# A change to a kernel

A Trainium2 kernel in raw Bass. Each change is traced through the code before it is run; then its result is given, and at the end why.

## The inputs

From the reference program:

~~~python
D_MODEL = 1024
BATCH = 1
SEQ = 256
DEPTH = 1
HEAD_DIM = 64
A_Q_HEADS = 8
A_KV_HEADS = 2
A_WINDOW = 128
B_GROUPS = ((128, 1), (512, 4), (2048, 16))
B_HEADS_PER_GROUP = 8
A_WIDTH = A_Q_HEADS * HEAD_DIM
B_WIDTH = B_HEADS_PER_GROUP * HEAD_DIM
N_BRANCHES = 2
N_BUCKETS = 32
MAX_DISTANCE = 1024
REL_HEADS = A_Q_HEADS + len(B_GROUPS) * B_HEADS_PER_GROUP
PROJ_SIZES = (A_WIDTH, A_KV_HEADS * HEAD_DIM, A_KV_HEADS * HEAD_DIM,
              len(B_GROUPS) * B_WIDTH, len(B_GROUPS) * B_WIDTH, len(B_GROUPS) * B_WIDTH,
              A_WIDTH, B_WIDTH, N_BRANCHES * D_MODEL)
IN_WIDTH = sum(PROJ_SIZES)
EPS = 1e-6
NEG_INF = -1e30
DEPTH_2 = 2
BRANCH_W = D_MODEL // 2
N_BRANCH = 3
NSA_HEADS = 8
NSA_GROUPS = 2
NSA_HPG = NSA_HEADS // NSA_GROUPS
NSA_DH = BRANCH_W // NSA_HEADS
NSA_KV = NSA_GROUPS * NSA_DH
CMP_BLOCK = 32
CMP_STRIDE = 16
CMP_HIDDEN = 2 * NSA_DH
SEL_BLOCK = 64
SEL_TOPK = 8
WINDOW = 512
Q_BLOCK = 128
RET_HEADS = 4
RET_DK = RET_DV // 2
def setup_inputs(seed=0):
    out = dict(first_inputs(seed))
    for name, value in second_inputs(seed + 1).items():
        if name != "x":
            out[name + "_2"] = value
    return out
def setup_inputs(seed=0):
    import zlib
    import numpy as np
    out = dict(_drawn_inputs(seed))
    spreads = {}
    factors = {'norm_gain': 8.0,
     'q_norm_a': 8.0,
     'k_norm_a': 8.0,
     'q_norm_b': 8.0,
     'k_norm_b': 8.0,
     'sink_a': 8.0,
     'b_merge': 8.0,
     'cmp_pe_k_2': 29.328,
     'ret_gn_2': 23.12,
     'conv_b_2': 162.706,
     'conv_ln_b_2': 51.696,
     'rel_table_2': 8.0,
     'norm_mix_2': 8.0,
     'cmp_w1_k_2': 8.0,
     'cmp_w2_k_2': 8.0,
     'cmp_pe_v_2': 8.0,
     'cmp_w1_v_2': 8.0,
     'cmp_w2_v_2': 8.0,
     'conv_w_2': 5.464,
     'conv_ln_g_2': 50.353,
     'norm_mlp_2': 8.0}
    for name, (base, spread) in spreads.items():
        noise = np.random.default_rng([zlib.crc32(name.encode()), seed]).standard_normal(out[name].shape)
        drawn = base * np.exp(spread * noise) if base else spread * noise
        out[name] = jnp.asarray(drawn.astype(out[name].dtype))
    for name, factor in factors.items():
        out[name] = (out[name] * factor).astype(out[name].dtype)
    return out
~~~

## The kernel

This version passes the check below. Parts that the changes do not touch are left out, as marked.

~~~python
from contextlib import ExitStack
import itertools
import numpy as np
import concourse.bass as bass
from concourse import mybir
F32 = mybir.dt.float32
F32R = mybir.dt.float32r
ALU = mybir.AluOpType
ACT = mybir.ActivationFunctionType
AX = mybir.AxisListType
P = 128
TOKENS, D = 256, 1024
NB = TOKENS // P
KC = D // P
HD = 64
H = 8
HALF = 4 * 512
PAIRS = [0, 4, 1, 5, 2, 6, 3, 7]
SLOTS = 6
HI_SLOTS = 3
EPS = 1e-6
MASKED = -1e30
LAYERS = 2
GROUPS = ((128, 1), (512, 4), (2048, 16))
N_CMP, CMP_STRIDE, CMP_LEN = 15, 16, 32
# ... lines 26 to 28 left out
TOEP = 3 * P
RUN = 2 * P
A_BIAS, B_BIAS = 2 * 3 * P, 5 * P
GELU_C, GELU_A = 0.7978845608028654, 0.044715
PAR_SIZES = dict(mlp=KC, gn=4, ln_g=4, ln_b=4, conv_b=4, conv_w=4 * TAPS, pe=32, w2k=P, w2v=HD)
PAR_AT, PAR = {}, 0
# ... lines 35 to 38 left out
FIRST = 20
FIRST_PANELS = ["qa", "kava", "qb0", "qb1", "qb2", "kb0", "kb1", "kb2", "vb0", "ga", "vb1", "vb2", "gb",
                "mg0", "mg1", "mg2", "mg3", "br00", "br01", "br10", "br11", "wo0", "wo1"]
NORMED = ["qa", "kava", "qb0", "qb1", "qb2", "kb0", "kb1", "kb2"]
# ... lines 43 to 45 left out
FIRST_WIDE = ["vb1", "vb2", "gb", "mg0", "mg1", "mg2", "mg3"]
LAYER_WIDE = ["qkr", "vr", "mg0", "mg1", "mg2", "mg3", "mg4", "mg5"]
# ... lines 48 to 62 left out
FIRST_HALVES = halves_of(FIRST_PANELS, ())
LAYER_HALVES = halves_of(LAYER_PANELS, ())
N_HALVES = len(LAYER_HALVES)
BY_TRANSFER = [f"{p}/1" for p in LAYER_WIDE[2:]]
BY_COLUMNS = ("cb", "ca", "k4", "q", *[f"ff{i}" for i in range(FF_PANELS)])
def transposed(name):
    return [f"{name}{b}" for b in range(NB)]
def by_columns(name):
    return [f"{name}{b}{i}" for i in range(2) for b in range(NB)]
def units_first():
    return [("A", h, 1) for h in PAIRS] + [("B", h, 2) for h in range(H)]
# ... lines 74 to 86 left out
    plan = {(p, s): [] for p in panels for s in range(KC)}
# ... lines 88 to 121 left out
FIRST_PLAN = make_plan(FIRST_WIDE, first_slots())
# ... lines 123 to 127 left out
def plan_tiles(plan, units):
    out = []
    for steps in plan.values():
        for e, u, *g in steps:
            if e == "S":
                out += [score_tile(units[2 * u + i], g[0]) for i in range(2)]
            elif e == "T":
                out += [f"T{units[u][0]}{units[u][1]}{g}" for g in range(units[u][2])]
            elif e in ("R0", "R2"):
                out += [e, f"R{int(e[1]) + 1}"]
            elif e == "g":
                out.append(f"g{u}")
            elif e in ("rot", "oR", "cv", "cz"):
                out += transposed(e)
# ... lines 142 to 149 stand in the diff
def last_half(name, p, halves):
    i = [h for h, _ in halves].index(name)
    return p.startswith("cmpH") or all(q != p for _, q in halves[i + 1:])
def used_before(name, halves):
# ... lines 154 to 159 stand in the diff
        self.before = before or [0] * buffers
        self.at, count = {}, list(self.before)
        start = sum(self.before)
        for i, n in enumerate(names):
# ... lines 164 to 166 left out
        self.after = count
        self.each = [c - b for c, b in zip(count, self.before)]
class Part:
    def __init__(self, tiles, panels, halves, high, names, l):
        self.turns = dict(tile=tiles, panel=panels, half=halves, high=high)
        self.halves = names
        self.l = l
    def turn(self, kind, name):
        t = self.turns[kind]
        b, before = t.at[name]
        return b, before if self.l is None else self.l * t.each[b] + before
# ... lines 178 to 192 left out
    at, end = {}, 0
    for name, size in sizes:
        at[name] = (end, end + size)
        end += size
    return at, end
AREA_1, END_1 = area_map([
    ("kbT", 3072), ("qbT", 3072), ("qaT", 1024), ("kaT", 256), ("va", 256), ("vb", 3072), ("sgb", 1024),
    ("mgt", 4096), ("L", 4 * 1024), ("PT", 2 * 1024), ("E", 2 * 2 * TOEP)])
# ... lines 201 to 206 left out
    at = AREA_2[name][0] + skip
# ... lines 208 to 219 left out
LOW_OF_BRANCH = (AREA_2["yc"], AREA_2["brT_lo"], within("L", 0, 1024))
# ... lines 221 to 226 left out
def block_kernel(nc, a, out):
    ctx = ExitStack()
    with ctx:
        def sb(name, *shape):
            return ctx.enter_context(nc.sbuf_tensor(name, [P, *shape], F32))
        def sem(name):
            return ctx.enter_context(nc.semaphore(name))
# ... lines 234 to 237 left out
        ring, ring_lo = both_types("ring", SLOTS + HI_SLOTS, HALF)
        hT = ctx.enter_context(nc.sbuf_tensor("hT", [P, 2, KC, TOKENS], F32R))
        hT_hi, hT_lo = hT[:, 0], hT[:, 1]
        x = sb("x", NB, D)
        tok = sb("tok", NB, D)
        ident = sb("ident", P)
        rope = sb("rope", NB, 2, HD // 2)
        par = sb("par", PAR)
        first = sb("first", FIRST)
        cw = sb("cw", 4, TAPS)
        fold = sb("fold", 2 * N_CMP)
        lnh = sb("lnh", 3, 4)
        stat = sb("stat", 256)
# ... lines 251 to 253 left out
        panel = [ctx.enter_context(nc.psum_tensor(f"panel{i}", [P, 2, 512], F32)) for i in range(2)]
        heads_out = ctx.enter_context(nc.psum_tensor("heads_out", [P, 2, TOKENS], F32))
# ... lines 256 to 258 left out
        def backwards(start, n, step=1, end=TOEP):
# ... lines 260 to 262 left out
        def one(name):
            if name == "sga":
                return decay[:, :, :].rearrange("p h t -> p (h t)")
            s, e = AREA_1[name]
            return area[:, s:e]
# ... lines 268 to 270 left out
        def parts(name, at, n):
            s = name[0] + at
            return area_r[:, s:s + n]
# ... lines 274 to 293 left out
        coef = stat[:, 190:222].rearrange("p (b u) -> p b u", b=2)
        zero = stat[:, 222:223]
        low = stat[:, 223:224]
        rstd_sq = st(232, 2)
        ss_last = st(238, 2)
# ... lines 299 to 305 stand in the diff
        first_high = sem("high_part_of_first_chunks_ready")
        first_low = sem("low_part_of_first_chunks_ready")
        par_loaded = sem("layer_parameters_loaded")
        bmerge_loaded = sem("merge_bias_loaded")
        gain_loaded = sem("norm_gain_loaded")
        x_high = sem("operand_high_part_ready")
        En_loaded = sem("layer_bias_loaded")
        E_loaded = [sem(f"head_bias{i}_loaded") for i in range(2)]
        E_used = sem("head_bias_used")
        half_loaded = [sem(f"half{i}_loaded") for i in range(SLOTS)]
        half_used = sem("half_used")
        high_ready = sem("high_part_ready")
        low_ready = sem("low_part_ready")
        negated = sem("negated_high_part_ready")
        low_added = [sem(f"low_part_of_slot{i}_added") for i in range(SLOTS)]
# ... lines 321 to 326 left out
        pad_ready = sem("constant_fill_ready")
# ... lines 328 to 391 left out
        part_1 = Part(TILES_1, PANELS_1, HALVES_1, HIGH_1, FIRST_HALVES, None)
        def layer(l):
            return Part(TILES_2, PANELS_2, HALVES_2, HIGH_2, LAYER_HALVES, l)
        def count(part, first_block, each, n):
            return n if part.l is None else part.l * each + (first_block + n)
# ... lines 397 to 402 left out
        def wait_used(eng, part, name):
# ... lines 404 to 408 left out
            else:
                n = used_before(name, part.halves)
                eng.wait_ge(half_used, count(part, PER["half_used"][0], PER["half_used"][1], n + 1))
        def width_of(name):
            return 4 * 280 if name.startswith("vsg") else 4 * 256 if name.startswith("kava") else HALF
        def places(part, n):
            if n < len(part.halves):
                name = part.halves[n][0]
                slot, before = part.turn("half", name)
                return name, slot, before, part.turns["high"].at[name][0]
            name = LAYER_HALVES[n - len(part.halves)][0]
            slot, before = HALVES_2.at[name]
# ... lines 421 to 425 left out
        def round_half(act, part, n):
            if past_end(part, n):
                return
            name, slot, before, hi = places(part, n)
            if n >= HI_SLOTS:
# ... lines 431 to 440 stand in the diff
        def by_transfer(part, n):
            if part.l is None:
                return n >= len(part.halves) and LAYER_HALVES[n - len(part.halves)][0] in BY_TRANSFER
            return LAYER_HALVES[n % N_HALVES][0] in BY_TRANSFER
        def lows_by_vector(part, n):
            if part.l is None:
                return min(n + 1, len(FIRST_HALVES)) + sum(h not in BY_TRANSFER for h, _ in LAYER_HALVES[:max(0, n + 1 - len(FIRST_HALVES))])
            done = sum(h not in BY_TRANSFER for h, _ in LAYER_HALVES[:n + 1]) + sum(h not in BY_TRANSFER for h, _ in LAYER_HALVES[:max(0, n + 1 - N_HALVES)])
            return len(FIRST_HALVES) + part.l * len(BY_VECTOR) + done
        def index_of(part, half):
            return [h for h, _ in part.halves].index(half)
        def round_after(act, part, *used):
            for half in used:
                round_half(act, part, index_of(part, half) + HI_SLOTS)
        def low_half(g, part, n):
            if past_end(part, n):
                return
            name, slot, _, hi = places(part, n)
# ... lines 459 to 474 stand in the diff
            return t[:, 4 * i:4 * i + 4, :].rearrange("p k (i b s) -> p k b i s", b=NB, s=2)[:, :, b]
        def first_branch_parts(t):
            if t == 0:
                return (parts(AREA_1["qaT"], 0, 1024).rearrange("p (c t) -> p c t", c=4),
# ... lines 479 to 485 left out
        def tile_of(eng, part, name):
            return tile[wait_done(eng, tile_done, part, "tile", name)]
        def panel_of(eng, part, name):
            return panel[wait_done(eng, panel_done, part, "panel", name)]
        def tile_sem(part, name):
            return tile_evicted[part.turn("tile", name)[0]]
# ... lines 492 to 504 left out
        def normalise_first(g, p):
# ... lines 506 to 520 left out
            else:
                unit = L[:, 2 * p % 4]
                g.tensor_tensor(unit, unit, c[:, :, 0:1].broadcast_to([P, NB, 2 * TOKENS]), ALU.mult).then_inc(scaled, 1)
        def normalise_layer(g, l, p):
# ... lines 525 to 532 left out
            g.tensor_tensor(spans[:, :, 1:3], c[:, 1].unsqueeze(2).broadcast_to([P, 2, 2]), gate[:, 1].unsqueeze(2).broadcast_to([P, 2, 2]),
                            ALU.mult).then_inc(pool_step, 1)
            g.wait_ge(pool_step, next(pool_steps))
            pair = two("L").rearrange("p (s j t) -> p s j t", s=4, t=P)[:, 2 * p % 4:2 * p % 4 + 2]
# ... lines 537 to 545 stand in the diff
                if i >= SLOTS:
                    wait_used(sp, part, part.halves[i - SLOTS][0])
                w = width_of(name)
                sp.dma_start(ring[:, slot, 0:w], source[:, 0:w]).then_inc(half_loaded[slot], 16)
            def load_first(i):
                name = FIRST_HALVES[i][0]
                load_half(part_1, name, a["w_first"][i])
# ... lines 553 to 559 stand in the diff
            for i in range(SLOTS, 20):
                load_first(i)
            Es = one("E").rearrange("p (s j) -> p s j", s=2)
            def load_bias(n):
                if n >= 2:
                    sp.wait_ge(E_used, n - 1)
                if n < 4:
                    sp.dma_start(Es[:, n % 2, 0:A_BIAS], a["first_bias"][n]).then_inc(E_loaded[n % 2], 16)
                else:
                    sp.dma_start(Es[:, n % 2, 0:B_BIAS], a["second_bias"][n - 4]).then_inc(E_loaded[n % 2], 16)
# ... lines 570 to 619 left out
            for b in range(NB):
                for c, ready in enumerate((result_high, result_ready)):
                    cs = slice(c * 512, (c + 1) * 512)
                    sp.wait_ge(ready, b + 1)
                    sp.dma_start(out.rearrange("(b p) d -> b p d", p=P)[b][:, cs], tok[:, b, cs]).then_inc(stored, 16)
            sp.wait_ge(stored, 64)
            sp.wait_ge(par_loaded, 16 * LAYERS)
            for s in range(SLOTS):
                sp.wait_ge(half_loaded[s], 16 * (HALVES_2.after[s] + (LAYERS - 1) * HALVES_2.each[s]))
        @block.tensor
        def _(pe):
# ... lines 631 to 635 left out
            def panel_for(part, name):
                b, before = part.turn("panel", name)
                if part.l is not None or before:
                    pe.wait_ge(panel_evicted[b], before * 2)
                return panel[b], panel_done[b]
            def wait_evicted(part, name):
                b, before = part.turn("tile", name)
                pe.wait_ge(tile_evicted[b], before + 1)
            def tile_after(part, name, names):
                for n in names:
                    if part.turn("tile", n)[0] != part.turn("tile", name)[0]:
# ... lines 647 to 655 stand in the diff
                    pe.wait_ge(low_ready, lows_by_vector(part, index_of(part, name)))
                return parts_of(part, name)
            def parts_of(part, name):
                return ring_lo[:, SLOTS + part.turn("high", name)[0], :], ring_lo[:, part.turn("half", name)[0], :]
            def both_parts(part, name):
                wait_parts(part, name)
                low, high = part.turn("half", name)[0], SLOTS + part.turn("high", name)[0]
                return ring_lo[:, low:high + 1:high - low, :]
            def rows_out(part, name, of, halves, width=512, plan=None, step=None, ready=None, after={}, by_block=False):
                ps, done = panel_for(part, name)
# ... lines 666 to 677 stand in the diff
                                          stop=False)
                        def low_weights(k, b):
                            return pe.matmul(ps[:, b, 0:width], of[0][:, 4 * i + k, b * P:(b + 1) * P], lo[:, k, :], start=False,
                                             stop=(i == len(halves) - 1 and k == 3))
                        for quarter in range(4):
# ... lines 683 to 685 left out
                            elif quarter == 2:
                                for b in range(NB):
                                    high_weights(3, b)
                                wait_parts(part, half)
                                for b in range(NB):
                                    low_weights(0, b)
                            else:
                                for k in range(1, 4):
                                    for b in range(NB):
                                        mm = low_weights(k, b)
                                mm.then_inc(done if i == len(halves) - 1 else half_used, 1)
# ... lines 697 to 702 left out
                    if by_block and i == len(halves) - 1:
                        wait_parts(part, half)
                        for b in range(NB):
                            for k in range(4):
                                high, low = (t[:, 4 * i + k, b * P:(b + 1) * P] for t in of)
                                pe.matmul(ps[:, b, 0:width], high, hi[:, k, :], start=False, stop=False)
                                pe.matmul(ps[:, b, 0:width], high, lo[:, k, :], start=False, stop=False)
# ... lines 710 to 733 stand in the diff
                    hi, lo = (w.rearrange("p (k n) -> p k n", k=KC) for w in wait_parts(part, f"{name}/{i}"))
                    for m in range(2):
                        cols, to = slice(m * P, (m + 1) * P), ps[:, i, m * TOKENS:(m + 1) * TOKENS]
                        for k in range(KC):
                            pe.matmul(to, hi[:, k, cols], hT_hi[:, k, :], start=(k == 0), stop=False)
                            pe.matmul(to, hi[:, k, cols], hT_lo[:, k, :], start=False, stop=False)
                            mm = pe.matmul(to, lo[:, k, cols], hT_hi[:, k, :], start=False, stop=(k == KC - 1))
                    mm.then_inc(half_used if i == 0 else done, 1)
            def wide_columns_out(part, i, groups=1, before_last=None, after={}):
                n = KC // groups
                for group in range(groups):
                    if group:
                        before_last()
                    for j in range(2):
                        name = f"ff{i}{j}"
                        if group == 0:
                            ps, done = panel_for(part, name)
                        else:
                            b, _ = part.turn("panel", name)
                            ps, done = panel[b], panel_done[b]
                        hi, lo = (w.rearrange("p (k n) -> p k n", k=KC) for w in wait_parts(part, f"ff{i}/{j}"))
# ... lines 755 to 767 left out
            def turn(part, name, source, n=4, rows=P):
                ps, done = tile_for(part, name)
                for i in range(n):
                    mm = pe.transpose(ps[0:rows, i * P:(i + 1) * P], source(i), ident[:, :])
                mm.then_inc(done, 1)
            def turn_columns(part, name, rows, i, ready, base):
                pe.wait_ge(ready, base + (i + 1))
                for b in range(NB):
                    turn(part, f"{name}{b}{i}", lambda c: rows[:, b, (4 * i + c) * P:(4 * i + c + 1) * P])
            def columns_ready(part, name, i):
                for b in range(NB):
                    wait_evicted(part, f"{name}{b}{i}")
            def project_merged(part, branch, of, last_chunk, base):
                rows_out(part, branch, of, [f"{branch}/0"], after={2: lambda: turn_columns(part, "m", tok, 0, merged, base)})
                rows_out(part, "wo0", of_h, two_halves("wo0"), ready=lambda i: columns_ready(part, "m", i),
                         after={2: lambda: turn_columns(part, "m", tok, 1, merged, base)})
# ... lines 784 to 789 left out
            def operand_ready(part, name):
                for b in range(NB):
                    for i in range(2):
                        wait_evicted(part, f"{name}{b}{i}")
# ... lines 794 to 805 stand in the diff
                for b in range(NB):
                    pe.wait_ge(head_normed, NB * n + b + 1)
# ... lines 808 to 815 stand in the diff
            qbT = one("qbT").rearrange("p (g c t) -> p g c t", g=3, c=4)
            kbT = one("kbT").rearrange("p (g c t) -> p g c t", g=3, c=4)
            va = one("va").rearrange("p (b n) -> p b n", b=2)
            vb = one("vb").rearrange("p (g b n) -> p g b n", g=3, b=2)
# ... lines 820 to 822 left out
            def scores_first(p, g):
                pair = units[2 * p:2 * p + 2]
                outs = [tile_for(part, score_tile(unit, g)) for unit in pair]
                mm = [None, None]
                for b in range(NB):
                    bs, to = slice(b * P, (b + 1) * P), slice(b * TOKENS, (b + 1) * TOKENS)
# ... lines 829 to 879 left out
            def outputs_first(p):
# ... lines 881 to 892 left out
                PT = one("PT").rearrange("p (s g b k t) -> p s g b k t", s=2, g=2, b=2, k=2)
# ... lines 894 to 918 left out
            for l in range(LAYERS):
# ... lines 920 to 936 left out
                PR = two("PR").rearrange("p (h n) -> p h n", h=RET_H)
# ... lines 938 to 1004 left out
                def outputs_layer(p):
# ... lines 1006 to 1012 left out
                    PT = two("PT").rearrange("p (s j) -> p s j", s=2)
# ... lines 1014 to 1100 left out
                for c in range(2):
                    rows_out(part, f"down{c}", hidden_parts(), [f"down{c}/{i}" for i in range(FF_PANELS)],
                             ready=lambda i: pe.wait_ge(squared, l * 8 + (i + 1)),
                             after=turn_next_at(part, 0, 8) if c == 1 and l < LAYERS - 1 else {},
                             by_block=c == 1 and l == LAYERS - 1)
        @block.scalar
        def _(act):
            def row_squares(b, n):
                return act.activation(tok[:, b, :], x[:, b, :], ACT.Square, accum_out=ss[:, b:b + 1]).then_inc(squares, 1)
            def evict_next(part, i, b):
                ps = tile_of(act, part, f"n{b}{i}")
                act.activation(hT_hi[:, 4 * i:4 * i + 4, b * P:(b + 1) * P], ps[:, :].rearrange("p (c t) -> p c t", c=4),
                               ACT.Copy).then_inc(x_high, 1)
            def finish_next(part):
                for b in range(NB):
                    act.wait_ge(h_ready, next_ready(part, 1, b))
                    if b:
                        act.wait_ge(squares, 2 + 4 * (0 if part.l is None else part.l + 1) + b)
# ... lines 1119 to 1144 stand in the diff
                p = NORMED[n]
                col = 8 + gain[p]
                for b in range(NB):
                    ps = tile_of(act, part, f"{p}{b}")
# ... lines 1149 to 1159 left out
                    act.activation(to, src, ACT.Identity, scale=first[:, col:col + 1])\
                       .then_inc(tile_sem(part, f"{p}{b}"), 1)
            act.wait_ge(pad_ready, PADS)
# ... lines 1163 to 1179 left out
            def step_first(e, u, g=0):
# ... lines 1181 to 1189 left out
                elif e == "T":
                    kind, h, n = units[u]
                    PT = one("PT").rearrange("p (s g j) -> p s g j", s=2, g=2)[:, u % 2]
# ... lines 1193 to 1264 left out
            for l in range(LAYERS):
# ... lines 1266 to 1293 left out
                def step_layer(e, u, g=0):
# ... lines 1295 to 1307 left out
                    elif e == "T":
                        kind, h, _ = units[u]
                        PT = two("PT").rearrange("p (s j) -> p s j", s=2)[:, u % 2]
# ... lines 1311 to 1429 left out
            for b in range(NB):
                if b:
                    act.wait_ge(squares, 4 * LAYERS + 2 + b)
                act.activation(unused, x[:, b, 0:512], ACT.Square, scale=D ** -0.5, accum_out=ss[:, b:b + 1]).then_inc(squares, 1)
            for b in range(NB):
                act.wait_ge(last_columns, b + 1)
                act.wait_ge(squares, 4 * LAYERS + 4 + b)
                act.activation(unused, x[:, b, 512:D], ACT.Square, scale=D ** -0.5, accum_out=ss_last[:, b:b + 1]).then_inc(squares, 1)
                act.wait_ge(last_root, b + 1)
                act.activation(tok[:, b, 0:512], tok[:, b, 0:512], ACT.Identity, scale=rstd[:, b:b + 1]).then_inc(result_high, 1)
        @block.vector
# ... lines 1441 to 1454 stand in the diff
                for n in range(lows[0], until):
                    low_half(v, part, n)
                lows[0] = until
            def operand_parts(part, tiles, b, i, gain):
                ps = tile_of(v, part, f"{tiles}{b}{i}")
                bs = slice(b * P, (b + 1) * P)
# ... lines 1461 to 1467 left out
                e.then_inc(tile_sem(part, f"{tiles}{b}{i}"), 1)
            def outputs_low_first(i):
                v.wait_ge(y_high, i + 1)
                hi, lo = (t[:, 2 * (i % 2):2 * (i % 2) + 2, :] for t in first_branch_parts(i // 2))
                v.tensor_tensor(lo, outputs_of_first(i).rearrange("p (c t) -> p c t", c=2), hi, ALU.subtract).then_inc(y_low, 1)
# ... lines 1473 to 1478 left out
            def scale_odd(p):
                u = 2 * p + 1
                L = one("L").rearrange("p (s b j) -> p s b j", s=4, b=2)[:, u % 4]
# ... lines 1482 to 1485 left out
            def low_tile(part, name, i, b, scale):
                ps = tile_of(v, part, f"{name}{b}{i}")
                ks, bs = slice(4 * i, 4 * i + 4), slice(b * P, (b + 1) * P)
                if part.l is None:
                    lo, of, hi = sorted_columns(hT_lo, i, b), ps[:, :].rearrange("p (c i s) -> p c i s", c=4, s=2), sorted_columns(hT_hi, i, b)
                else:
                    lo, of, hi = hT_lo[:, ks, bs], ps[:, :].rearrange("p (c t) -> p c t", c=4), hT_hi[:, ks, bs]
                v.scalar_tensor_tensor(lo, of, scale, hi, ALU.mult, ALU.subtract).then_inc(tile_sem(part, f"{name}{b}{i}"), 1)
            def merged_low(part, i, base):
# ... lines 1495 to 1517 stand in the diff
            staged = tok[:, :, :].rearrange("p b (s n) -> p b s n", s=2)
            units = units_first()
            Es = one("E").rearrange("p (s j) -> p s j", s=2)
            def bias_of(u):
                return u // 2 if u < H else u - 4
            def logits_group(u, g):
                kind, h, n = units[u]
                L = one("L").rearrange("p (s b j) -> p s b j", s=4, b=2)[:, u % 4]
# ... lines 1526 to 1533 left out
                for b in range(NB):
                    init = first[:, 12 + h:13 + h] if kind == "A" else low
                    if g == 0:
                        at = backwards(P * (1 - b), TOKENS, end=TOEP * (1 + (u % 2 if kind == "A" else 0)))
# ... lines 1538 to 1657 left out
            def add_columns(part, name, c, scale=None, split=False, ready=None):
                ps = panel_of(v, part, name)
                cs = slice(c * 512, (c + 1) * 512)
                for b in range(NB):
                    if scale is None:
                        v.tensor_tensor(x[:, b, cs], x[:, b, cs], ps[:, b, :], ALU.add).then_inc(panel_sem(part, name), 1)
# ... lines 1664 to 1669 left out
                    if ready:
                        v.drain().then_inc(ready, 1)
                v.drain().then_inc(x_updated, 1)
            def gain_columns(part, c, b):
                cs = slice(c * 512, (c + 1) * 512)
                v.tensor_tensor(tok[:, b, cs], x[:, b, cs], two("gain")[:, cs], ALU.mult).then_inc(h_ready, 1)
# ... lines 1676 to 1682 stand in the diff
                                    ALU.subtract).then_inc(tile_sem(part, f"n{b}{c}"), 1)
            def finish():
                last = layer(LAYERS - 1)
                gain = two("gain")
# ... lines 1687 to 1700 left out
                for b in range(NB):
                    v.wait_ge(last_root, b + 1)
                    v.tensor_scalar(tok[:, b, 512:D], tok[:, b, 512:D], rstd[:, b:b + 1], None, ALU.mult).then_inc(result_ready, 1)
# ... lines 1704 to 2151 left out
    at = np.arange(P)[:, None] + np.arange(P)[None, :]
# ... lines 2153 to 2160 left out
    first = np.stack(tiles((1, 0, -1), P, 1, 0), 2).reshape(2, H // 2, P, 3 * P).transpose(1, 2, 0, 3).reshape(H // 2, P, A_BIAS)
# ... lines 2162 to 2173 left out
    half = HD // 2
# ... lines 2175 to 2188 left out
def pack(inputs):
# ... lines 2190 to 2200 left out
        cs = slice(512 * c, 512 * c + 512)
# ... lines 2202 to 2204 left out
    halves = {p: chunks(c) for p, c in cols.items()}
    w_first = np.stack([pad_half(halves[p][int(n.split("/")[1])]) for n, p in FIRST_HALVES])
    w_layers, par = [], []
    for l in range(LAYERS):
        w = f["w_in_2"][l]
        at = dict(kc=512, vc=640, ks=768, vs=896, kw=1024, vw=1152)
# ... lines 2211 to 2229 left out
        halves = {p: column_chunks(c) if p in BY_COLUMNS else chunks(c) for p, c in cols.items()}
# ... lines 2231 to 2237 left out
        par.append(np.concatenate(
            [by_partition(f["norm_mlp_2"][l]), by_partition(f["ret_gn_2"][l]),
             by_partition(f["conv_ln_g_2"][l]), by_partition(f["conv_ln_b_2"][l]), by_partition(f["conv_b_2"][l]),
             f["conv_w_2"][l].T.reshape(4, P, TAPS).transpose(1, 0, 2).reshape(P, 4 * TAPS), *pe,
             f["cmp_w2_k_2"][l], f["cmp_w2_k_2"][l], f["cmp_w2_v_2"][l]], 1))
    w_layers += [np.zeros((P, HALF), np.float32)] * SLOTS
# ... lines 2244 to 2251 stand in the diff
        decay=decay_table(), rope=rope_table())
def kernel(**inputs):
    import concourse.bacc as bacc
    from concourse.bass_utils import run_bass_kernel_spmd
# ... lines 2256 to 2265 left out
~~~

## The check

Each version is built for the chip and then run in the instruction-level simulator with its race detector on. The run must end, and the outputs must be finite and agree with the reference within bounds. A version can fail by a data race, a semaphore race, a deadlock, NaN or inf, wrong values, a read of memory that it has not written, or a refusal by the build. The simulator fills memory that was never written with NaN and refuses most reads of bytes that still belong to an earlier tile.

## Change 1, to the kernel above

~~~diff
--- before.py
+++ after.py
@@ -142,8 +142,7 @@
             elif e not in ("V", "O", "E", "N", "X", "h", "cmpN", "ro0", "ro1"):
                 out.append(e)
     return out
-FIRST_TILES = (by_columns("x")
-               + [t for p in NORMED for t in transposed(p)] + plan_tiles(FIRST_PLAN, units_first())
+FIRST_TILES = ([t for p in NORMED for t in transposed(p)] + plan_tiles(FIRST_PLAN, units_first())
                + by_columns("m") + by_columns("n"))
 LAYER_TILES = (["rs"] + plan_tiles(LAYER_PLAN, units_layer())
                + by_columns("m") + by_columns("z") + by_columns("n"))
@@ -154,6 +153,9 @@
     i = [h for h, _ in halves].index(name)
     return sum(not last_half(h, p, halves) for h, p in halves[:i])
 PADS = 4
+WARM = 9
+X_CHUNKS = ((0, 1), (1, 2), (2, 4), (4, 8))
+QA_CHUNKS = ((0, 0, 1), (0, 1, 2), (0, 2, 4), (1, 0, 2), (1, 2, 4))
 X_UPDATES = 2 * (1 + 2 * LAYERS)
 class Turns:
     def __init__(self, names, buffers, before=None):
@@ -299,7 +301,13 @@
         rstd_half = st(234, 2)
         minus_one = st(236, 2)
         coef_of_spans = stat[:, 240:252].rearrange("p (i u j) -> p i u j", i=2, j=3)
-        loaded = sem("identity_and_first_gains_loaded")
+        loaded = sem("first_gains_loaded")
+        ident_loaded = sem("identity_loaded")
+        columns_loaded = [sem(f"x_columns{i}_loaded") for i in range(len(X_CHUNKS))]
+        qa_loaded = [sem(f"first_weights{i}_loaded") for i in range(3)]
+        columns_high = sem("high_part_of_x_columns_ready")
+        columns_low = sem("low_part_of_x_columns_ready")
+        zeros_ready = sem("zero_operands_ready")
         rope_loaded = sem("rotation_loaded")
         x_loaded = [sem(f"x{b}_loaded") for b in range(NB)]
         x_again = sem("x_in_natural_order_loaded")
@@ -431,10 +439,6 @@
                 wait_used(act, part, part.halves[n - HI_SLOTS][0])
             act.wait_ge(half_loaded[slot], before * 16 + 16)
             w = width_of(name)
-            if part.l is None and n == 0:
-                act.activation(ring_lo[:, SLOTS + hi, 0:w // 2], ring[:, slot, 0:w // 2], ACT.Copy).then_inc(first_high, 1)
-                act.activation(ring_lo[:, SLOTS + hi, w // 2:w], ring[:, slot, w // 2:w], ACT.Copy).then_inc(high_ready, 1)
-                return
             act.activation(ring_lo[:, SLOTS + hi, 0:w], ring[:, slot, 0:w], ACT.Copy).then_inc(high_ready, 1)
             if by_transfer(part, n):
                 act.activation(ring_lo[:, slot, 0:w], ring[:, slot, 0:w], ACT.Copy, scale=-1.0).then_inc(negated, 1)
@@ -459,16 +463,16 @@
             if by_transfer(part, n):
                 return
             w = width_of(name)
-            if part.l is None and n == 0:
-                g.wait_ge(first_high, 1)
-                g.tensor_tensor(ring_lo[:, slot, 0:w // 2], ring[:, slot, 0:w // 2], ring_lo[:, SLOTS + hi, 0:w // 2], ALU.subtract)\
-                 .then_inc(first_low, 1)
-                g.wait_ge(high_ready, 1)
-                g.tensor_tensor(ring_lo[:, slot, w // 2:w], ring[:, slot, w // 2:w], ring_lo[:, SLOTS + hi, w // 2:w], ALU.subtract)\
-                 .then_inc(low_ready, 1)
-                return
             g.wait_ge(high_ready, count(part, len(FIRST_HALVES), N_HALVES, n + 1))
             g.tensor_tensor(ring_lo[:, slot, 0:w], ring[:, slot, 0:w], ring_lo[:, SLOTS + hi, 0:w], ALU.subtract).then_inc(low_ready, 1)
+        def x_columns():
+            return one("mgt")[:, 0:KC * TOKENS].rearrange("p (k t) -> p k t", k=KC)
+        def qa_parts(k):
+            slot, hi = (part_1.turns[t].at[f"qa/{k // 4}"][0] for t in ("half", "high"))
+            cs = slice(k % 4 * 512, (k % 4 + 1) * 512)
+            return ring[:, slot, cs], ring_lo[:, SLOTS + hi, cs], ring_lo[:, slot, cs]
+        def qa_count(k):
+            return k - k // 4
         def next_ready(part, i, b):
             return (0 if part.l is None else 4 * (part.l + 1)) + 2 * i + b + 1
         def sorted_columns(t, i, b):
@@ -537,9 +541,10 @@
             g.tensor_tensor(pair, pair, spans.unsqueeze(3).broadcast_to([P, 2, 3, P]), ALU.mult).then_inc(scaled, 2)
         @block.sync
         def _(sp):
-            sorted_x = a["x"].rearrange("(i b s) d -> b i s d", b=NB, s=2)
-            sp.dma_start(x[:, 0, :], sorted_x[0]).then_inc(x_loaded[0], 16)
-            sp.dma_start(x[:, 1, :], sorted_x[1]).then_inc(x_loaded[1], 16)
+            for n, (i, s, end) in enumerate(QA_CHUNKS):
+                slot = part_1.turn("half", f"qa/{i}")[0]
+                ready = half_loaded[slot] if end == 4 else qa_loaded[n - i]
+                sp.dma_start(ring[:, slot, s * 512:end * 512], a["w_first"][i][:, s * 512:end * 512]).then_inc(ready, 16)
             def load_half(part, name, source):
                 i = [h for h, _ in part.halves].index(name)
                 slot = part.turn("half", name)[0]
@@ -553,7 +558,13 @@
                 if name == "mg0/0":
                     sp.dma_start(one("mgt").rearrange("p (c b n) -> p c b n", c=4, b=2)[:, :, 0, :],
                                  a["b_merge"].rearrange("(c n) -> c n", c=4).partition_broadcast(P)).then_inc(bmerge_loaded, 16)
-            for i in range(SLOTS):
+            sorted_x = a["x"].rearrange("(i b s) d -> b i s d", b=NB, s=2)
+            for i in range(2, 4):
+                load_first(i)
+            for b in range(NB):
+                sp.dma_start(x[:, b, :], sorted_x[b]).then_inc(x_loaded[b], 16)
+            sp.dma_start(ident[:, :], a["ident"]).then_inc(ident_loaded, 16)
+            for i in range(4, SLOTS):
                 load_first(i)
             sp.dma_start(rope[:, :, :, :], a["rope"]).then_inc(rope_loaded, 16)
             sp.dma_start(par[:, :], a["par"][0]).then_inc(par_loaded, 16)
@@ -647,9 +658,7 @@
                         wait_evicted(part, n)
                 return tile_for(part, name)
             def wait_parts(part, name):
-                if name == "qa/0":
-                    pe.wait_ge(first_low, 1)
-                elif part.l is not None and name in BY_TRANSFER:
+                if part.l is not None and name in BY_TRANSFER:
                     slot = part.turn("half", name)[0]
                     pe.wait_ge(low_added[slot], 16 * (part.l * len(TRANSFERS[slot]) + TRANSFERS[slot].index(name) + 1))
                 else:
@@ -666,12 +675,9 @@
                 for i, half in enumerate(halves):
                     if ready:
                         ready(i)
-                    if half == "qa/0":
-                        wait_parts(part, half)
-                    else:
-                        pe.wait_ge(high_ready, count(part, len(FIRST_HALVES), N_HALVES, index_of(part, half) + 1))
+                    pe.wait_ge(high_ready, count(part, len(FIRST_HALVES), N_HALVES, index_of(part, half) + 1))
                     hi, lo = (w[:, 0:4 * width].rearrange("p (k n) -> p k n", k=4) for w in parts_of(part, half))
-                    if half != "qa/0" and not (by_block and i == len(halves) - 1):
+                    if not (by_block and i == len(halves) - 1):
                         def high_weights(k, b):
                             for t in of:
                                 pe.matmul(ps[:, b, 0:width], t[:, 4 * i + k, b * P:(b + 1) * P], hi[:, k, :], start=(i == k == 0 and t is of[0]),
@@ -710,24 +716,6 @@
                                 mm = pe.matmul(ps[:, b, 0:width], low, hi[:, k, :], start=False, stop=(k == 3))
                             mm.then_inc(done if b else first_block_done, 1)
                         continue
-                    for k in range(4):
-                        first, last = i == 0 and k == 0, i == len(halves) - 1 and k == 3
-                        if half == "qa/0" and k == 2:
-                            pe.wait_ge(low_ready, 1)
-                        for b in range(NB):
-                            high, low = (t[:, 4 * i + k, b * P:(b + 1) * P] for t in of)
-                            pe.matmul(ps[:, b, 0:width], high, hi[:, k, :], start=first, stop=False)
-                            pe.matmul(ps[:, b, 0:width], high, lo[:, k, :], start=False, stop=False)
-                            mm = pe.matmul(ps[:, b, 0:width], low, hi[:, k, :], start=False, stop=last)
-                        if last:
-                            mm.then_inc(done, 1)
-                        elif k == 3:
-                            mm.then_inc(half_used, 1)
-                        if plan:
-                            for e in plan[name, 4 * i + k]:
-                                step(*e)
-                        if 4 * i + k in after:
-                            after[4 * i + k]()
             def columns_out(part, name):
                 ps, done = panel_for(part, name)
                 for i in range(2):
@@ -794,12 +782,37 @@
             of_h = (hT_hi, hT_lo)
             two_halves = lambda n: [f"{n}/0", f"{n}/1"]
             part = part_1
-            pe.wait_ge(loaded, 16 * 2)
-            for i in range(2):
-                for b in range(NB):
-                    if i == 0:
-                        pe.wait_ge(x_loaded[b], 16)
-                    turn(part, f"x{b}{i}", lambda c: x[:, b, (4 * i + c) * P:(4 * i + c + 1) * P])
+            pe.wait_ge(zeros_ready, 1)
+            zeros = parts(AREA_1["L"], 2048, P + 512)
+            for _ in range(WARM):
+                pe.matmul(heads_out[:, :, :].rearrange("p c t -> p (c t)"), zeros[:, 0:P], zeros[:, P:P + 512], start=True, stop=True)
+            def first_panel_products():
+                ps, done = panel_for(part, "qa")
+                def low_weights(k):
+                    if k % 4 == 3:
+                        pe.wait_ge(low_ready, k // 4 + 1)
+                    else:
+                        pe.wait_ge(first_low, qa_count(k) + 1)
+                    for b in range(NB):
+                        mm = pe.matmul(ps[:, b, :], hT_hi[:, k, b * P:(b + 1) * P], qa_parts(k)[2], start=False, stop=(k == KC - 1))
+                    if k == 3:
+                        mm.then_inc(half_used, 1)
+                    elif k == KC - 1:
+                        mm.then_inc(done, 1)
+                for k in range(KC):
+                    pe.wait_ge(columns_high, k + 1)
+                    if k % 4 == 3:
+                        pe.wait_ge(high_ready, k // 4 + 1)
+                    else:
+                        pe.wait_ge(first_high, qa_count(k) + 1)
+                    for b in range(NB):
+                        pe.matmul(ps[:, b, :], hT_hi[:, k, b * P:(b + 1) * P], qa_parts(k)[1], start=(k == 0), stop=False)
+                    if k:
+                        low_weights(k - 1)
+                    pe.wait_ge(columns_low, k + 1)
+                    for b in range(NB):
+                        pe.matmul(ps[:, b, :], hT_lo[:, k, b * P:(b + 1) * P], qa_parts(k)[1], start=False, stop=False)
+                low_weights(KC - 1)
             staged = tok[:, :, :].rearrange("p b (s n) -> p b s n", s=2)
             def turn_heads(n):
                 p = NORMED[n]
@@ -808,8 +821,12 @@
                     turn(part, f"{p}{b}", lambda c: staged[:, b, n % 2, c * P:(c + 1) * P], n=1 if p == "kava" else 4)
             for n, p in enumerate(FIRST_PANELS[:10]):
                 between = {3: lambda: turn_heads(0)} if p == "qb0" else {}
-                rows_out(part, p, of_h, two_halves(p), 256 if p == "kava" else 512,
-                         ready=(lambda i: columns_ready(part, "x", i)) if p == "qa" else None, after=between)
+                if p == "qa":
+                    first_panel_products()
+                    continue
+                if p == "qb0":
+                    pe.wait_ge(ident_loaded, 16)
+                rows_out(part, p, of_h, two_halves(p), 256 if p == "kava" else 512, after=between)
                 if 2 <= n <= len(NORMED):
                     turn_heads(n - 1)
             qaT, kaT = one("qaT").rearrange("p (c t) -> p c t", c=4), one("kaT")
@@ -1119,26 +1136,27 @@
                     act.activation(two("sq")[:, 0:D], x[:, b, :], ACT.Square, accum_out=ss[:, b:b + 1]).then_inc(squares, 1)
                     evict_next(part, 1, b)
             part = part_1
-            act.dma_start(ident[:, :], a["ident"]).then_inc(loaded, 16)
             act.dma_start(first[:, :], a["first"]).then_inc(loaded, 16)
-            act.wait_ge(loaded, 16 * 2)
-            def evict_x(i, b):
-                ps = tile_of(act, part, f"x{b}{i}")
-                for c in range(4):
-                    k = 4 * i + c
-                    e = act.activation(hT_hi[:, k, b * P:(b + 1) * P], ps[:, c * P:(c + 1) * P], ACT.Identity, scale=first[:, k:k + 1])
-                e.then_inc(x_high, 1)
-            for b in range(NB):
-                evict_x(0, b)
-            round_half(act, part, 0)
-            for b in range(NB):
-                evict_x(1, b)
-            round_half(act, part, 1)
+            for i, (s, end) in enumerate(X_CHUNKS):
+                act.dma_start(x_columns()[:, s:end, :], a["x_columns"][:, s:end, :]).then_inc(columns_loaded[i], 16)
+            act.wait_ge(pad_ready, 1)
+            act.activation(stat[:, 254:255], zero, ACT.Identity)
+            act.wait_ge(loaded, 16)
+            for k in range(KC):
+                for i, (s, _) in enumerate(X_CHUNKS):
+                    if s == k:
+                        act.wait_ge(columns_loaded[i], 16)
+                act.activation(hT_hi[:, k, :], x_columns()[:, k, :], ACT.Identity, scale=first[:, k:k + 1]).then_inc(columns_high, 1)
+                for n, (i, s, end) in enumerate(QA_CHUNKS):
+                    if 4 * i + s == k:
+                        act.wait_ge(half_loaded[part.turn("half", f"qa/{i}")[0]] if end == 4 else qa_loaded[n - i], 16)
+                whole, high, _ = qa_parts(k)
+                act.activation(high, whole, ACT.Copy).then_inc(high_ready if k % 4 == 3 else first_high, 1)
+            for n in range(2, HI_SLOTS):
+                round_half(act, part, n)
             for b in range(NB):
                 act.wait_ge(x_loaded[b], 16)
                 row_squares(b, b)
-            for n in range(2, HI_SLOTS):
-                round_half(act, part, n)
             squares_of = one("L")[:, 0:1024].rearrange("p (b n) -> p b n", b=2)
             gain = dict(qa=0, kava=1, qb0=2, qb1=2, qb2=2, kb0=3, kb1=3, kb2=3)
             def evict_heads(n):
@@ -1441,14 +1459,14 @@
         def _(v):
             part = part_1
             v.memset(zero, 0.0).then_inc(pad_ready, 1)
+            v.memset(parts(AREA_1["L"], 2048, P + 512).bitcast(F32), 0.0).then_inc(zeros_ready, 1)
             v.memset(low, -3.0e38).then_inc(pad_ready, 1)
             v.memset(half_power, -0.5).then_inc(pad_ready, 1)
             v.memset(minus_one, -1.0).then_inc(pad_ready, 1)
-            v.wait_ge(loaded, 16 * 2)
+            v.wait_ge(loaded, 16)
             for c in (8, 10):
                 e = v.tensor_scalar(first[:, c:c + 1], first[:, c:c + 1], HD ** -0.5, None, ALU.mult)
             e.then_inc(cw_ready, 1)
-            v.tensor_tensor(fold[0:4 * N_CMP, :], ident[0:4 * N_CMP, 0:2 * N_CMP], ident[0:4 * N_CMP, 2 * N_CMP:4 * N_CMP], ALU.add)
             lows = [0]
             def lows_to(part, half):
                 until = index_of(part, half) + HI_SLOTS + 1
@@ -1495,23 +1513,20 @@
                 for b in range(NB):
                     v.wait_ge(merged_high, base + (2 * i + b + 1))
                     low_tile(part, "m", i, b, 0.5)
-            def first_low_tile(i, b):
-                v.wait_ge(x_high, 2 * i + b + 1)
-                ps = tile_of(v, part, f"x{b}{i}")
-                bs = slice(b * P, (b + 1) * P)
-                for c in range(4):
-                    k = 4 * i + c
-                    e = v.scalar_tensor_tensor(hT_lo[:, k, bs], ps[:, c * P:(c + 1) * P], first[:, k:k + 1], hT_hi[:, k, bs],
-                                               ALU.mult, ALU.subtract)
-                e.then_inc(tile_sem(part, f"x{b}{i}"), 1)
-            for b in range(NB):
-                first_low_tile(0, b)
-            low_half(v, part, 0)
-            for b in range(NB):
-                first_low_tile(1, b)
-            low_half(v, part, 1)
+            for k in range(KC):
+                v.wait_ge(columns_high, k + 1)
+                v.scalar_tensor_tensor(hT_lo[:, k, :], x_columns()[:, k, :], first[:, k:k + 1], hT_hi[:, k, :], ALU.mult, ALU.subtract)\
+                 .then_inc(columns_low, 1)
+                if k % 4 == 3:
+                    v.wait_ge(high_ready, k // 4 + 1)
+                else:
+                    v.wait_ge(first_high, qa_count(k) + 1)
+                whole, high, low_part = qa_parts(k)
+                v.tensor_tensor(low_part, whole, high, ALU.subtract).then_inc(low_ready if k % 4 == 3 else first_low, 1)
             for n in range(2, HI_SLOTS):
                 low_half(v, part, n)
+            v.wait_ge(ident_loaded, 16)
+            v.tensor_tensor(fold[0:4 * N_CMP, :], ident[0:4 * N_CMP, 0:2 * N_CMP], ident[0:4 * N_CMP, 2 * N_CMP:4 * N_CMP], ALU.add)
             v.wait_ge(rstd_ready, 1)
             lows[0] = HI_SLOTS
             squares_of = one("L")[:, 0:1024].rearrange("p (b n) -> p b n", b=2)
@@ -1676,7 +1691,7 @@
             def next_low(part, c):
                 bd = 1 if part.l is None else part.l + 2
                 for b in range(NB):
-                    v.wait_ge(x_high, 4 * bd + 2 * c + b + 1)
+                    v.wait_ge(x_high, 4 * (bd - 1) + 2 * c + b + 1)
                     ps = tile_of(v, part, f"n{b}{c}")
                     ks, bs = slice(4 * c, 4 * c + 4), slice(b * P, (b + 1) * P)
                     v.tensor_tensor(hT_lo[:, ks, bs], ps[:, :].rearrange("p (c t) -> p c t", c=4), hT_hi[:, ks, bs],
@@ -2244,8 +2259,9 @@
     par.append(np.zeros((P, PAR), np.float32))
     gains = np.stack([np.concatenate([f[n][0], f[n][0]]) for n in ("q_norm_a", "k_norm_a", "q_norm_b", "k_norm_b")], 1)
     first_bias, second_bias, later_bias = bias_tables(f["rel_bias"], f["rel_table_2"])
+    x_sorted = f["x"][0].reshape(P // 2, NB, 2, D).transpose(1, 0, 2, 3).reshape(TOKENS, D)
     return dict(
-        x=f["x"][0], w_first=w_first, w_layers=np.stack(w_layers), par=np.stack(par),
+        x=f["x"][0], x_columns=x_sorted.T.reshape(KC, P, TOKENS).transpose(1, 0, 2), w_first=w_first, w_layers=np.stack(w_layers), par=np.stack(par),
         first=np.concatenate([by_partition(f["norm_gain"][0]), gains, np.tile(f["sink_a"][0:1], (P, 1))], 1),
         first_bias=first_bias, second_bias=second_bias, later_bias=later_bias, b_merge=f["b_merge"][0].reshape(-1),
         gains=np.concatenate([f["norm_mix_2"], f["norm_final_2"][None]]), ident=np.eye(P, dtype=np.float32),
~~~

### Trace

1. The hunks, in order.
- `FIRST_TILES` loses the four `x` tiles.
- New constants `WARM`, `X_CHUNKS`, `QA_CHUNKS`.
- New semaphores `ident_loaded`, `columns_loaded[0..3]`, `qa_loaded[0..2]`, `columns_high`, `columns_low`, `zeros_ready`; `loaded` now counts one DMA.
- `round_half` and `low_half` lose their `n == 0` branch.
- New `x_columns()` (`mgt[0:2048]`), `qa_parts`, `qa_count`.
- Sync queue: five chunk loads of `qa/0` and `qa/1`, then halves 2 and 3, `x`, `ident`, halves 4 and 5.
- `wait_parts` and `rows_out` lose the `qa/0` path.
- TensorE: nine warm-up matmuls from `L[2048:2688]` into `heads_out`; `first_panel_products`; a wait on `ident_loaded` before `qb0`.
- ScalarE: four loads of `x_columns`, a dummy write to `stat[:, 254:255]`, a loop over k.
- VectorE: a memset of `L[2048:2688]`, a loop over k, `fold` moved.
- `next_low` waits for `x_high` 4 lower.
- `pack` adds `x_columns`.

2. Chunk semaphores. `ready = half_loaded[slot] if end == 4 else qa_loaded[n - i]`. n=0 gives `qa_loaded[0]`, n=1 `qa_loaded[1]`, n=2 `half_loaded` of `qa/0`, n=3 (i=1) `qa_loaded[2]`, n=4 `half_loaded` of `qa/1`. Each `half_loaded` still gets 16 for the first use, so the final `HALVES_2.after` count holds. ScalarE waits where `4 * i + s == k`: k=0, 1, 2, 4, 6. Chunk k=3 lies in (0,2,4), k=5 in (1,0,2), k=7 in (1,2,4), all waited earlier. `columns_loaded` waits fall at k=0, 1, 2, 4 and cover all eight.

3. High and low counts. `qa_count(k) + 1` for k=0,1,2,4,5,6 is 1,2,3,4,5,6, matching six `first_high` and six `first_low` increments. `high_ready` and `low_ready` rise at k=3 and k=7, to 1 and 2. `round_half(2)` makes 3, and `low_half(2)` waits `n + 1` = 3. All consistent.

4. TensorE panel. Each `ps[:, b, :]` is 512 fp32, one bank. `start=(k == 0)` opens each bank once. Trip k=1: high(1), `low_weights(0)` after `first_low` ≥ 1, then `hT_lo[1]` after `columns_low` ≥ 2. VectorE produces both without waiting on TensorE, so no cycle. `half_used` rises in `low_weights(3)`, issued in trip k=4. The last read of the `qa/0` high slot is the `hT_lo` product of trip 3, earlier; the Trainium skill (PSUM — Partial Sum Buffer) states that matmuls complete in program order. `done` sits on `low_weights(7)`, the last matmul.

5. Does `x_columns` in `mgt` collide with the `b_merge` load? That DMA runs under `name == "mg0/0"` and writes `mgt` columns 0:512 and 1024:1536 among others. `mg0/0` is half 26, and `load_half` waits `wait_used` on half 20 first. That signal comes from TensorE, which passed `columns_low` ≥ 8; VectorE's k=7 read followed `columns_high` ≥ 8. The chain orders both readers before the DMA.

6. Token order. The old load put token `4i + 2b + s` on partition (i, s) of block b. `reshape(64, NB, 2, D).transpose(1, 0, 2, 3)` gives rows (b, i, s), the same order. `x_columns[p, k, t]` is feature `128k + p`, scaled by `first[:, k]` as before.

7. `x_high`. Four increments of `evict_x` are gone. `next_low` with bd=1 now waits 1..4, met by `evict_next`. Other waiters on `x_high` are not printed.

8. Removed waits. TensorE lost `loaded` ≥ 32; `ident` is now covered by `ident_loaded` before `qb0`, whose `after[3]` holds the first transpose. TensorE lost `x_loaded`, and no longer reads `x` here. ScalarE and VectorE wait `loaded` ≥ 16 for `first`. `fold` follows `v.wait_ge(ident_loaded, 16)`. Whether any reader of `ident` on another engine relied on `loaded` is not printed. The tile turns shift by four names; producer and consumer use the same `Turns`.

9. The dummy activation reads `zero` after `pad_ready` ≥ 1, the first memset, all increments coming from VectorE. Column 254 lies past `coef_of_spans` (240:252) and within 256; the other `st` places are left out. `row_squares` now follows `round_half(2)`, which has no `wait_used` since 2 < `HI_SLOTS`.

10. Later use of the warm-up memory. `L[2048:2688]` is next written by VectorE, which waits on later TensorE signals, which complete after the warm-up matmuls; `heads_out` is next written by TensorE itself. `squares_of` uses `L[0:1024]`, disjoint. `zeros_ready` orders the memset before the reads. Shapes: stationary [128,128], moving [128,512], output 2 × 256 fp32, one bank.

11. Legality of the warm-up operands. `parts` returns `area_r[:, s:s + n]`, by its name and its use beside `hT` the float32r view, so the matmuls consume float32r. The writer is `v.memset(parts(...).bitcast(F32), 0.0)`: an fp32 write, not a float32r one. Every printed float32r operand in the passing code is produced through a float32r destination: `act.activation(ring_lo[...], ring[...], ACT.Copy)`, `v.tensor_tensor(ring_lo[...], ...)`, `hT` declared `F32R`, and `lo` in `outputs_low_first` from `parts`. Is an fp32 writer of a float32r matmul operand refused? The Trainium skill (DMA: Bandwidth & Descriptors) treats a write into float32r as a cast from float32, so the two are distinct types to the build. On a verifier rule for producers the Trainium skill does not say.

12. Evidence in the code on that question. The ring slots are loaded by plain DMA through `ring` (fp32), then overwritten through `ring_lo` before TensorE reads them, so the last writer there is float32r. The warm-up is the only printed place where the last writer of a float32r operand has another type. The same `area` tensor, however, takes fp32 writes elsewhere (`L`, `mgt`), and the ring takes fp32 DMA writes on the very bytes later read as float32r, so any such check tolerates mixed writers of one tensor. The value 0.0 has the same bits in both views, so the simulated numbers are unaffected. The printed lines leave a refusal possible and do not establish it.

13. Weighing. Steps 2 to 10 close on printed lines: counts agree, no cycle exists, and the layout matches. No fault is certain. Two risks remain: the fp32 memset feeding float32r matmuls, which the build would refuse before anything runs, and an unprinted waiter on `x_high` or `loaded`. The riskiest new access that can be traced is `x_columns` sharing `mgt` with the `b_merge` load, closed by `wait_used(sp, part, part.halves[i - SLOTS][0])`. The forecast is a pass, with a refusal at build as the next most likely outcome.

Verdict before the run: it passes the check (chance of passing: 62 in 100).

### Result

The version passed the check. It also gave the right result on a Trainium2 chip.

## Why change 1 passed

A near version read memory that it had not written, or went out of bounds:

~~~text
RuntimeError: Attempt to read data for sbuf tensor area_parts_50 (id: 20) accessed memory that's potentially conflicting with
  - area (line 233, 
~~~

From that version to this one:

~~~diff
--- before.py
+++ after.py
@@ -1460,5 +1460,5 @@
             part = part_1
             v.memset(zero, 0.0).then_inc(pad_ready, 1)
-            v.memset(one("L")[:, 2048:2048 + P + 512], 0.0).then_inc(zeros_ready, 1)
+            v.memset(parts(AREA_1["L"], 2048, P + 512).bitcast(F32), 0.0).then_inc(zeros_ready, 1)
             v.memset(low, -3.0e38).then_inc(pad_ready, 1)
             v.memset(half_power, -0.5).then_inc(pad_ready, 1)
~~~

The weakest place was the operand of the new warm-up matmuls. TensorE reads `zeros = parts(AREA_1["L"], 2048, P + 512)`, and `parts` returns `area_r[:, s:s + n]`. `one("L")` returns `area[:, s:e]`, another name for the same bytes.

The passing line is `v.memset(parts(AREA_1["L"], 2048, P + 512).bitcast(F32), 0.0).then_inc(zeros_ready, 1)`. It writes `L` columns 2048 to 2688 under the name that TensorE reads; the bitcast changes only the type. `pe.wait_ge(zeros_ready, 1)` orders it before the nine matmuls.

The near version wrote the same 640 columns through `one("L")[:, 2048:2048 + P + 512]`. The message refuses a read of `area_parts_50` as conflicting with `area`. It names no instruction; the reader is likely the first warm-up matmul, and `area_parts_50` is likely `area_r`, whose definition is left out.

The rule comes from the message and the check's description: the simulator refuses most reads through one tensor name of bytes that belong to another. Other printed reads of a second view follow a write through it, as with `g.tensor_tensor(ring_lo[:, slot, 0:w], ...)` or the new `low_part`.

The zero bits would likely be the same on a chip; no chip run of the near version is shown. The passing version ran correctly on a chip.

The trace in hindsight. Steps 11 and 12 found the deciding memset but tested it for the wrong risk, a build refusal over types. They never noted that writing through `parts` gives writer and reader one tensor name, which is what keeps the read legal. Step 13 named the `mgt` reuse as the riskiest access that can be traced. Steps 2 to 10 carried the forecast, and their counts hold: six `first_high` increments, `mg0/0` as half 26.

Step 12 goes wrong where it speaks of mixed writers of one tensor: the message lists `area_parts_50` and `area` as separate tensors, and `both_types` returns `ring` and `ring_lo` as two, so the fp32 writes that it cites go through another tensor than the float32r operand and show nothing about a check on that operand's writer. Step 11 also quotes `v.tensor_tensor(ring_lo[...], ...)` where the code prints `g.tensor_tensor`.

The result settles the doubts: the build accepted the fp32 memset feeding those matmuls, and no unprinted waiter on `x_high` or `loaded` broke. Steps 5, 7, 8, 9 and 10 rested partly on left-out lines; step 11 guessed the type of `area_r`.

To carry over. When a change adds a read through one of two tensor names over the same SBUF bytes, check that the last write before it goes through that same name, as the memset here does with a bitcast.
